# A change to a kernel

A Trainium2 kernel in Tile for eight cores. Each change is traced through the code before it is run; then its result is given, and at the end why.

## The inputs

From the reference program:

~~~python
D_MODEL = 2048
BATCH = 1
SEQ = 256
DEPTH = 2
N_MEM = 256
EPS = 1e-6
N_EVEN = (DEPTH + 1) // 2
N_ODD = DEPTH // 2
SB_HEADS = 4
SB_HEAD_DIM = 256
SB_WIDTH = SB_HEADS * SB_HEAD_DIM
SB_BLOCK = 128
SB_MASK_VALUE = -1e4
POOL_WINDOWS = (2, 4, 8, 16)
POOL_GROUPS = len(POOL_WINDOWS)
POOL_WIDTH = D_MODEL - SB_WIDTH
POOL_GROUP_DIM = POOL_WIDTH // POOL_GROUPS
EVEN_IN = 3 * SB_WIDTH + POOL_WIDTH
GLA_HEADS = 4
GLA_KEY_DIM = D_MODEL // 2
GLA_VAL_DIM = D_MODEL
GLA_HK = GLA_KEY_DIM // GLA_HEADS
GLA_HV = GLA_VAL_DIM // GLA_HEADS
GLA_GATE_RANK = 16
GLA_GATE_NORMALIZER = 16.0
GLA_CHUNK = 64
ODD_IN = 2 * GLA_KEY_DIM + 2 * GLA_VAL_DIM + GLA_GATE_RANK
X_HEADS = 4
X_HEAD_DIM = D_MODEL // X_HEADS
D_FF = -(-8 * D_MODEL // (3 * 256)) * 256
kernel_name = "stickbreak_pool_gla_hybrid_trunk"
F32 = jnp.float32
_drawn_inputs = setup_float32
def setup_float32(seed: int = 0) -> dict:
    key = jax.random.key(0)
    ks = jax.random.split(key, 20)
    def nrm(k, shape, fan_in):
        return jax.random.normal(k, shape, F32) * (fan_in ** -0.5)
    D = D_MODEL
    return {
        "x": jax.random.normal(ks[0], (BATCH, SEQ, D), F32),
        "mem": jax.random.normal(ks[1], (BATCH, N_MEM, D), F32),
        "norms": 1.0 + 0.1 * jax.random.normal(ks[2], (DEPTH, 6, D), F32),
        "mem_norm": 1.0 + 0.1 * jax.random.normal(ks[3], (D,), F32),
        "even_w_in": nrm(ks[4], (N_EVEN, D, EVEN_IN), D),
        "pool_w": nrm(ks[5], (N_EVEN, POOL_GROUPS, POOL_GROUP_DIM, POOL_GROUP_DIM), POOL_GROUP_DIM),
        "pool_scale": 1.0 + 0.1 * jax.random.normal(ks[6], (N_EVEN, POOL_WIDTH), F32),
        "even_w_out": nrm(ks[7], (N_EVEN, D, D), D),
        "odd_w_in": nrm(ks[8], (N_ODD, D, ODD_IN), D),
        "gla_gate_w": nrm(ks[9], (N_ODD, GLA_GATE_RANK, GLA_KEY_DIM), GLA_GATE_RANK),
        "gla_gate_b": 0.1 * jax.random.normal(ks[10], (N_ODD, GLA_KEY_DIM), F32),
        "gla_gnorm": 1.0 + 0.1 * jax.random.normal(ks[11], (N_ODD, GLA_HV), F32),
        "odd_w_out": nrm(ks[12], (N_ODD, GLA_VAL_DIM, D), GLA_VAL_DIM),
        "xattn_wq": nrm(ks[13], (DEPTH, D, D), D),
        "xattn_wk": nrm(ks[14], (DEPTH, D, D), D),
        "xattn_wv": nrm(ks[15], (DEPTH, D, D), D),
        "xattn_wo": nrm(ks[16], (DEPTH, D, D), D),
        "ffn_w_gate": nrm(ks[17], (DEPTH, D, D_FF), D),
        "ffn_w_up": nrm(ks[18], (DEPTH, D, D_FF), D),
        "ffn_w_down": nrm(ks[19], (DEPTH, D_FF, D), D_FF),
    }
def setup_float32(seed=0):
    import zlib
    import numpy as np
    out = dict(_drawn_inputs(seed))
    spreads = {}
    factors = {}
    for name, (base, spread) in spreads.items():
        noise = np.random.default_rng([zlib.crc32(name.encode()), seed]).standard_normal(out[name].shape)
        drawn = base * np.exp(spread * noise) if base else spread * noise
        out[name] = __import__('jax').numpy.asarray(drawn.astype(out[name].dtype))
    for name, factor in factors.items():
        out[name] = (out[name] * factor).astype(out[name].dtype)
    return out
def setup_inputs():
    return {k: jnp.asarray(v).astype(jnp.bfloat16) for k, v in setup_float32(0).items()}
~~~

## The kernel

This version passes the check below.

~~~python
import numpy as np
import concourse.bass as bass
from concourse import mybir
from concourse.replica_groups import get_cc_xor_peer_info
ALL = ("core_a", "core_b", "hbm")
BF = mybir.dt.bfloat16
F32 = mybir.dt.float32
ACTF = mybir.ActivationFunctionType
OP = mybir.AluOpType
ET = mybir.EngineType
D = 2048
EPS = 1e-6
GROUPS = [list(range(8))]
NEG = -1e4
NSLOT = 14
AHEAD = 0.6
WARM = 0.5
SET = "natural_log_exp_and_others"
BIG = 3e38
def input_shard_spec():
    col = (None, None, ALL)
    return {
        "x": col,
        "mem": col,
        "norms": col,
        "mem_norm": (ALL,),
        "even_w_out": col,
        "odd_w_out": col,
        "gla_gate_w": col,
        "gla_gate_b": (None, ALL),
        "gla_gnorm": (None, "hbm"),
        "pool_w": (None, ("core_a", "core_b"), None, None),
        "pool_scale": (None, ("core_a", "core_b")),
        "xattn_wq": col,
        "xattn_wk": col,
        "xattn_wv": col,
        "xattn_wo": col,
        "ffn_w_gate": col,
        "ffn_w_up": col,
        "ffn_w_down": (None, ALL, None),
    }
def _core_table():
    t = np.zeros((8, 128, 2 + 384), np.float32)
    q = np.arange(256)[None, :]
    k = np.arange(256)[:, None]
    for c in range(8):
        s = c % 2
        w = (2, 4, 8, 16)[c // 2]
        band = np.where((k <= q) & (k > q - w), 1.0 / np.minimum(q + 1, w), 0.0) - (k == q)
        t[c, :, 0] = 1 - s
        t[c, :, 1] = s
        t[c, :, 2:130] = s * band[:128, :128]
        t[c, :, 130:258] = s * band[:128, 128:]
        t[c, :, 258:386] = s * band[128:, 128:]
    return t
def Y(lat=0.0, *need, bulk=False):
    return lat, need, bulk
def kernel(tc, ins, outs):
    Kernel(tc, ins, outs).run()
class Kernel:
    def __init__(self, tc, ins, outs):
        self.tc, self.nc, self.ins, self.out = tc, tc.nc, ins, outs[0]
    def bc(self, dst, src, pattern, kind="repeat"):
        sem = self.sems.pop(0)
        inc = self.cc.remote_dma_broadcast_einops(dst, src, remote_sem=sem, **{kind: pattern})
        self.cc.wait_inc(sem, inc, acquire=[dst])
    def p2p(self, dst_of, src, acquire, own=False):
        sem = self.sems.pop(0)
        for arm in self.tc.SwitchCoreId([ET.Pool], n=128):
            par = arm.logical & 1
            p = get_cc_xor_peer_info(arm.logical, 1)
            self.cc.remote_dma(dst_of(par), src, remote_sem=sem, pid=p.peer_pid, routing_id=p.peer_routing_id, dma_engine_mask=p.peer_dma_mask)
            if own:
                self.cc.remote_dma(dst_of(par), src, remote_sem=sem, pid=arm.pa.pnc, routing_id=arm.pa.rid, dma_engine_mask=0xFFFF)
        self.cc.wait_inc(sem, 32 if own else 16, acquire=acquire)
    def bank(self):
        return self.pacc.tile([128, 512], F32, name="acc", tag="acc")
    def small(self, shape, dt=F32):
        return self.psm.tile(shape, dt, name="psm", tag="psm")
    SHARED = {(256, F32): ("f1", 8), (256, BF): ("b1", 6), (128, F32): ("fh", 6)}
    OWN = {"gr", "hsrc0", "hsrc1", "ssrc0", "ssrc1", "gss0", "gss1", "kt", "vt"}
    def wt(self, shape, name, dt=BF, bufs=2):
        n = int(np.prod(shape[1:]))
        own = name in self.OWN or (n, dt) not in self.SHARED or shape[0] != 128
        if own:
            return self.wk.tile(shape, dt, name=name, tag=name, bufs=bufs)
        tag, nb = self.SHARED[(n, dt)]
        return self.wk.tile(shape, dt, name=name, tag=tag, bufs=nb)
    def rep_b(self, ap, n):
        return ap.unsqueeze(1).to_broadcast([128, n, ap.shape[-1]])
    def mm(self, out, lhsT, rhs, start, stop):
        n = int(np.prod(rhs.shape[1:]))
        self.clock += n * (0.00208 if rhs.dtype == F32 else 0.00052)
        return self.nc.tensor.matmul(out, lhsT, rhs, start=start, stop=stop, skip_group_check=True)
    def run(self):
        tc, nc = self.tc, self.nc
        with (
            tc.sbuf_pool(name="const", bufs=1) as self.cp,
            tc.sbuf_pool(name="wts", bufs=1) as self.wp,
            tc.sbuf_pool(name="work", bufs=2) as self.wk,
            tc.tile_pool(name="pacc", bufs=4, space=bass.MemoryType.PSUM) as self.pacc,
            tc.tile_pool(name="psm", bufs=4, space=bass.MemoryType.PSUM) as self.psm,
        ):
            self.buffers()
            with tc.collective(replica_groups=GROUPS, shared_outs=[b[:] for b in self.shared], sems=72) as self.cc:
                self.sems = list(self.cc.sems)
                with tc.manual_schedule(engines={ET.PE, ET.Activation, ET.DVE, ET.Pool, ET.SP}):
                    self.body()
    def buffers(self):
        cp = self.cp
        self.shared = []
        def sh(shape, name, dt=BF):
            t = cp.tile(shape, dt, name=name)
            self.shared.append(t)
            return t
        self.hG = [sh([128, 8, 2, 128], f"hG{t}") for t in range(2)]
        self.oG = [sh([128, 8, 2, 128], f"oG{t}") for t in range(2)]
        flat = [o[:].rearrange("p r j f -> p (r j f)") for o in self.oG]
        self.rG = [[f[:, 1024 * j:1024 * j + 1024].rearrange("p (r f) -> p r f", r=8) for j in range(2)] for f in flat]
        self.mG = sh([128, 8, 2, 256], "mG")
        self.stG = [[sh([8, 128], f"stG{t}{g}", F32) for g in range(2)] for t in range(2)]
        self.stM = sh([8, 256], "stM", F32)
        self.qk = [sh([128, 2, 2, 128], f"qk{t}") for t in range(2)]
        self.xS = [sh([128, 256], f"xS{t}", F32) for t in range(2)]
        self.gS = [sh([128, (t + 1) * 128], f"gS{t}", F32) for t in range(2)]
        self.oS = [sh([1, 128], f"oS{t}", F32) for t in range(2)]
        self.stgen = [0, 0]
        self.cur_h = self.hG
    def consts(self):
        nc, cp, ins = self.nc, self.cp, self.ins
        g = nc.gpsimd
        self.ident = cp.tile([128, 128], BF, name="ident")
        g.memset(self.ident[:], 1.0)
        g.affine_select(out=self.ident[:], in_=self.ident[:], pattern=[[-1, 128]], compare_op=OP.is_equal, fill=0.0, base=0, channel_multiplier=1)
        self.ones_c = cp.tile([128, 1], BF, name="ones_c")
        g.memset(self.ones_c[:], 1.0)
        self.ones8 = cp.tile([8, 128], F32, name="ones8")
        g.memset(self.ones8[:], 1.0 / D)
        self.ones1 = cp.tile([1, 128], F32, name="ones1")
        g.memset(self.ones1[:], 1.0 / 512)
        self.eps = cp.tile([128, 1], F32, name="eps")
        g.memset(self.eps[:], EPS)
        self.onesf = cp.tile([128, 128], F32, name="onesf")
        g.memset(self.onesf[:], 1.0)
        self.tri = cp.tile([128, 128], F32, name="tri")
        g.affine_select(out=self.tri[:], in_=self.onesf[:], pattern=[[-1, 128]], compare_op=OP.is_ge, fill=0.0, base=0, channel_multiplier=1)
        self.cap = cp.tile([128, 256], F32, name="cap")
        g.memset(self.cap[:], BIG)
        g.affine_select(out=self.cap[:, 128:256], in_=self.cap[:, 128:256], pattern=[[1, 128]], compare_op=OP.is_gt, fill=NEG, base=0, channel_multiplier=-1)
        self.caus = cp.tile([128, 256], F32, name="caus")
        g.memset(self.caus[:], 1.0)
        g.affine_select(out=self.caus[:, 128:256], in_=self.caus[:, 128:256], pattern=[[1, 128]], compare_op=OP.is_ge, fill=0.0, base=0, channel_multiplier=-1)
        self.rst = cp.tile([128, 128], F32, name="rst")
        g.memset(self.rst[:], 1.0)
        g.memset(self.rst[:, 0:1], 0.0)
        g.memset(self.rst[:, 64:65], 0.0)
    def load_small(self):
        nc, cp, ins = self.nc, self.cp, self.ins
        pid = nc.sync.partition_id()
        self.pid = pid
        self.dmas = []
        self.arrive = {}
        self.loaded = 0.0
        self.xin = cp.tile([128, 2, 256], BF, name="xin")
        nc.sync.dma_start(out=self.xin[:], in_=ins["x"][0].rearrange("(t p) c -> p t c", p=128))
        rows = cp.tile([38, 128], BF, name="rows")
        nc.scalar.dma_start(out=rows[0:24, :], in_=ins["norms"].rearrange("l i (j p) -> (l i j) p", p=128))
        nc.scalar.dma_start(out=rows[24:26, :], in_=ins["mem_norm"].rearrange("(j p) -> j p", p=128))
        nc.scalar.dma_start(out=rows[26:28, :], in_=ins["gla_gnorm"].rearrange("o (j p) -> (o j) p", p=128))
        nc.sync.dma_start(out=rows[28:29, :], in_=ins["gla_gate_b"][:, :])
        nc.sync.dma_start(out=rows[29:31, :], in_=ins["pool_scale"].rearrange("o (j p) -> (o j) p", p=128))
        self.rows = rows
        self.memin = cp.tile([128, 2, 256], BF, name="memin")
        nc.sync.dma_start(out=self.memin[:], in_=ins["mem"][0].rearrange("(t p) c -> p t c", p=128))
        table = nc.inline_tensor(_core_table())
        self.ctab = cp.tile([128, 386], F32, name="ctab")
        nc.sync.dma_start(out=self.ctab[:], in_=table[bass.ds(pid, 1), :, :].rearrange("o p f -> (o p) f"))
    def slot(self, name):
        return self.wp.tile([128, 2048], BF, name=name, tag="w", bufs=NSLOT)
    def wdma(self, out, in_):
        d = self.nc.sync.dma_start(out=out, in_=in_)
        mb = int(np.prod(out.shape)) * 2 / 2**20
        left = AHEAD
        for prev, pmb in reversed(self.dmas):
            left -= pmb
            if left < 0:
                info = mybir.DependencyInfo(mybir.DependencyClass.Sync, mybir.DependencyReason.DATA)
                self.tc.add_manual_dep(d.ins, prev.ins.name, info, reason="few loads in flight")
                break
        self.dmas.append((d, mb))
        self.loaded += mb
    def eta(self):
        return 4.0 + 3.9 * self.loaded
    def load_w(self, name, src, n=256):
        per = 2048 // n
        res = []
        v = src.rearrange("(j p) c -> p j c", p=128)
        for i in range(16 // per):
            t = self.slot(f"{name}_{i}")[:].rearrange("p (j c) -> p j c", c=n)
            self.wdma(t, v[:, i * per:(i + 1) * per, :])
            res.append(t)
        self.arrive[name] = self.eta()
        return lambda k: res[k // per][:, k % per, :]
    def load_in0(self):
        off = (self.pid % 2) * 1024 + (self.pid // 2) * 256
        src = self.ins["even_w_in"][0]
        wa, self.win0v = [self.load_w(f"win0{i}", src[:, bass.ds(off + 2048 * i, 256)]) for i in range(2)]
        self.win0 = lambda k, c: wa(k)[:, 128 * c:128 * c + 128]
    def load_in1(self):
        nc, pid = self.nc, self.pid
        src = self.ins["odd_w_in"][0]
        self.w1a = self.cp.tile([128, 16, 16], BF, name="w1a")
        self.wdma(self.w1a[:], src[:, 6144:6160].rearrange("(j p) c -> p j c", p=128))
        self.gw = self.cp.tile([16, 128], BF, name="gw")
        nc.sync.dma_start(out=self.gw[:], in_=self.ins["gla_gate_w"][0])
        self.w1k = self.load_w("w1k", src[:, bass.ds(pid * 128 + 1024, 128)], 128)
        self.w1q = self.load_w("w1q", src[:, bass.ds(pid * 128, 128)], 128)
        self.w1v = self.load_w("w1v", src[:, bass.ds(pid * 256 + 2048, 256)])
        self.w1r = self.load_w("w1r", src[:, bass.ds(pid * 256 + 4096, 256)])
    def xw(self, which, l):
        return self.load_w(f"w{which}{l}", self.ins["xattn_w" + which][l])
    def load_up(self, l):
        nc, ins = self.nc, self.ins
        gs = []
        for i in range(8):
            t = self.wp.tile([128, 2, 1408], BF, name=f"wgu{i}", tag="gu", bufs=8)
            rs = slice(256 * i, 256 * i + 256)
            self.wdma(t[:, :, 0:704], ins["ffn_w_gate"][l, rs, :].rearrange("(j p) c -> p j c", p=128))
            self.wdma(t[:, :, 704:1408], ins["ffn_w_up"][l, rs, :].rearrange("(j p) c -> p j c", p=128))
            gs.append(t)
            self.arrive[f"gu{l}{i}"] = self.eta()
        return gs
    def load_down(self, l):
        nc, ins = self.nc, self.ins
        wd = []
        for i in range(6):
            t = self.slot(f"wd{i}")
            if i == 0:
                self.wdma(t[64:128, :], ins["ffn_w_down"][l, 0:64, :])
                self.wdma(t[0:64, :], ins["ffn_w_down"][l, 0:64, :])
            else:
                self.wdma(t[:], ins["ffn_w_down"][l, 128 * i - 64:128 * i + 64, :])
            wd.append(t)
        self.arrive[f"wd{l}"] = self.eta()
        return wd
    def prologue(self):
        nc, cp = self.nc, self.cp
        nc.scalar.preload_act_table_set(SET)
        pc = self.small([128, 38], BF)
        nc.tensor.transpose(pc[:, 0:31], self.rows[0:31, :], self.ident[0:31, 0:31])
        self.cols = cp.tile([128, 38], F32, name="cols")
        nc.vector.tensor_copy(out=self.cols[:, 0:31], in_=pc[:, 0:31])
    def prep_pool(self):
        nc, cp = self.nc, self.cp
        m0, m1 = self.ctab[:, 0:1], self.ctab[:, 1:2]
        self.poolw = cp.tile([128, 2, 256], BF, name="poolw")
        for a in range(2):
            nc.vector.tensor_scalar(out=self.poolw[:, a, :], in0=self.pw[:, a, :], scalar1=m1, scalar2=None, op0=OP.mult)
            ps = self.poolw[:, a, 128 * a:128 * a + 128]
            nc.vector.scalar_tensor_tensor(out=ps, in0=self.ident[:], scalar=m0, in1=ps, op0=OP.mult, op1=OP.add)
        self.oscale = cp.tile([128, 2], F32, name="oscale")
        nc.vector.tensor_scalar(out=self.oscale[:], in0=self.cols[:, 29:31], scalar1=m1, scalar2=m0, op0=OP.mult, op1=OP.add)
    def gcol(self, l, i, j):
        k = (l * 6 + i) * 2 + j
        return self.cols[:, k:k + 1]
    def stat_send(self, src_sq, dst, n=128, J=2):
        nc = self.nc
        row = self.small([1, n])
        for j in range(J):
            self.mm(row[:], self.ones_c[:], src_sq[:, j, :], j == 0, j == J - 1)
        rs = self.wt([1, n], f"srow{n}", F32, 2 if n == 128 else 1)
        nc.vector.tensor_copy(out=rs[:], in_=row[:])
        self.bc(dst, rs[:], "R p f -> S (R p) f")
    def rstd(self, psum, n, name, bufs=2):
        nc = self.nc
        r = self.wt([128, n], name, F32, bufs)
        nc.scalar.activation(out=r[:], in_=psum, func=ACTF.Ln, bias=self.eps[:])
        nc.scalar.activation(out=r[:], in_=r[:], func=ACTF.Exp, scale=-0.5)
        return r
    def rep_stat(self, st, n, name, bufs=2):
        ps = self.small([128, n])
        self.mm(ps[:], self.ones8[:], st, True, True)
        return self.rstd(ps[:], n, name, bufs=bufs)
    def col_stat(self, st, name):
        ps = self.small([128, 1])
        self.mm(ps[:], st, self.ones8[:, 0:1], True, True)
        return self.rstd(ps[:], 1, name)
    def next_st(self, t):
        g = self.stgen[t] % 2
        self.stgen[t] += 1
        return self.stG[t][g]
    def send_h(self, t, h):
        self.bc(self.hG[t][:], h, "R p j f -> S p R j f")
    def start_x(self, t):
        nc = self.nc
        ps = self.small([128, 2, 128], BF)
        for j in range(2):
            nc.tensor.transpose(ps[:, j, :], self.xin[:, t, 128 * j:128 * j + 128], self.ident[:])
        xs = self.cp.tile([128, 2, 128], F32, name=f"xs{t}")
        h = self.wt([128, 2, 128], f"hsrc{t}")
        for j in range(2):
            nc.vector.tensor_scalar(out=h[:, j, :], in0=ps[:, j, :], scalar1=self.gcol(0, 0, j), scalar2=None, op0=OP.mult)
        self.send_h(t, h[:])
        sq = self.wt([128, 2, 128], "sq")
        nc.scalar.activation(out=sq[:], in_=ps[:], func=ACTF.Square)
        nc.vector.tensor_copy(out=xs[:], in_=ps[:])
        self.xs[t] = xs
        st = self.next_st(t)
        self.cur_st[t] = st
        return lambda: self.stat_send(sq, st[:])
    def hk(self, t, k):
        return self.hG[t][:, k // 2, k % 2, :]
    def start_mem(self):
        nc = self.nc
        mt, sq = [self.wt([128, 8, 128], f"a2a{j}", bufs=1)[:, 0:4, :].rearrange("p (j h) f -> p j (h f)", j=2) for j in range(2)]
        for t in range(2):
            ps = self.small([128, 2, 128], BF)
            for j in range(2):
                nc.tensor.transpose(ps[:, j, :], self.memin[:, t, 128 * j:128 * j + 128], self.ident[:])
            nc.scalar.activation(out=sq[:, :, 128 * t:128 * t + 128], in_=ps[:], func=ACTF.Square)
            for j in range(2):
                nc.vector.tensor_scalar(out=mt[:, j, 128 * t:128 * t + 128], in0=ps[:, j, :], scalar1=self.cols[:, 24 + j:25 + j], scalar2=None, op0=OP.mult)
        self.bc(self.mG[:], mt, "R p j f -> S p R j f")
        self.stat_send(sq, self.stM[:], n=256)
    def mem_stat(self):
        nc = self.nc
        ps = self.small([128, 256])
        self.mm(ps[:], self.ones8[:], self.stM[:], True, True)
        self.rsm = self.cp.tile([128, 256], F32, name="rsm")
        nc.scalar.activation(out=self.rsm[:], in_=ps[:], func=ACTF.Ln, bias=self.eps[:])
        nc.scalar.activation(out=self.rsm[:], in_=self.rsm[:], func=ACTF.Exp, scale=-0.5)
        pc = self.small([128, 2])
        for i in range(2):
            self.mm(pc[:, i:i + 1], self.stM[:, 128 * i:128 * i + 128], self.ones8[:, 0:1], True, True)
        self.rsmc = self.cp.tile([128, 2], F32, name="rsmc")
        nc.scalar.activation(out=self.rsmc[:], in_=pc[:], func=ACTF.Ln, bias=self.eps[:])
        nc.scalar.activation(out=self.rsmc[:], in_=self.rsmc[:], func=ACTF.Exp, scale=-0.5)
    def filler(self):
        nc = self.nc
        yield Y(8.0)
        for l in range(2):
            w = self.W[f"wk{l}"]
            ps = self.bank()
            for c in range(2):
                for q in range(2):
                    yield Y(0, f"wk{l}", bulk=True)
                    for k in range(8 * q, 8 * q + 8):
                        self.mm(ps[:, 256 * c:256 * c + 256], w(k)[:, 128 * c:128 * c + 128], self.mG[:, k // 2, k % 2, :], k == 0, k == 15)
            if l == 0:
                self.mem_stat()
            kt = self.wt([128, 2, 256], "kt", bufs=2)
            nc.vector.tensor_tensor(out=kt[:], in0=ps[:].rearrange("p (c m) -> p c m", c=2), in1=self.rep_b(self.rsm[:], 2), op=OP.mult)
            self.kT[l] = kt
            self.event(f"kT{l}", 0.8)
            w = self.W[f"wv{l}"]
            ps = self.bank()
            for c in range(2):
                for q in range(2):
                    yield Y(0, f"wv{l}", bulk=True)
                    for k in range(8 * q, 8 * q + 8):
                        self.mm(ps[:, 256 * c:256 * c + 256], self.mG[:, k // 2, k % 2, 128 * c:128 * c + 128], w(k), k == 0, k == 15)
            v = self.wt([128, 2, 256], "vt", bufs=2)
            for c in range(2):
                nc.vector.tensor_scalar(out=v[:, c, :], in0=ps[:, 256 * c:256 * c + 256], scalar1=self.rsmc[:, c:c + 1], scalar2=None, op0=OP.mult)
            self.vm[l] = v
            self.event(f"vm{l}", 0.8)
    def finish(self, t, y, l, i, nxt):
        nc = self.nc
        xs = self.xs[t]
        sq = self.wt([128, 2, 128], "sq")
        nc.scalar.activation(out=sq[:], in_=y, func=ACTF.Square)
        yg = self.wt([128, 2, 128], "yg", F32)
        for j in range(2):
            nc.scalar.activation(out=yg[:, j, :], in_=y[:, j, :], func=ACTF.Copy, scale=self.gcol(l, i, j))
        yield Y(0.55)
        st = self.next_st(t)
        self.stat_send(sq, st[:])
        yield Y(1.7)
        rs = self.rep_stat(st[:], 128, "rsf")
        nc.vector.tensor_tensor(out=yg[:], in0=yg[:], in1=self.rep_b(rs[:], 2), op=OP.mult)
        if nxt is not None:
            nc.vector.tensor_tensor(out=xs[:], in0=xs[:], in1=yg[:], op=OP.add)
            h = self.wt([128, 2, 128], f"hsrc{t}")
            nc.vector.tensor_scalar(out=h[:, 0, :], in0=xs[:, 0, :], scalar1=self.gcol(*nxt, 0), scalar2=None, op0=OP.mult)
            nc.scalar.activation(out=h[:, 1, :], in_=xs[:, 1, :], func=ACTF.Copy, scale=self.gcol(*nxt, 1))
            self.send_h(t, h[:])
            sq2 = self.wt([128, 2, 128], "sq")
            nc.scalar.activation(out=sq2[:], in_=xs[:], func=ACTF.Square)
            yield Y(2.4)
            st2 = self.next_st(t)
            self.stat_send(sq2, st2[:])
            self.cur_st[t] = st2
            yield Y(1.3)
        else:
            o = self.wt([128, 2, 128], "obf")
            nc.vector.tensor_tensor(out=o[:], in0=xs[:], in1=yg[:], op=OP.add)
            yield Y(1.6)
            ps = self.small([128, 256], BF)
            for j in range(2):
                nc.tensor.transpose(ps[:, 128 * j:128 * j + 128], o[:, j, :], self.ident[:])
            ob = self.wt([128, 256], "ob")
            nc.vector.tensor_copy(out=ob[:], in_=ps[:])
            self.bc(self.oG[t][:], ob[:].rearrange("p (j f) -> p j f", j=2), "R p j f -> S p R j f")
            nc.sync.dma_start(out=self.out[0, 128 * t:128 * t + 128, :], in_=self.oG[t][:].rearrange("p r j f -> p (r j f)"))
    def send_o(self, t, o):
        self.bc(self.oG[t][:], o[:], "R p j f -> S p R j f")
    def out_proj(self, t, w):
        ps = self.small([128, 2, 128])
        for c in range(2):
            for k in range(16):
                self.mm(ps[:, c, :], w(k)[:, 128 * c:128 * c + 128], self.oG[t][:, k // 2, k % 2, :], k == 0, k == 15)
        return ps[:]
    def even(self, t):
        nc = self.nc
        yield Y(2.0, "win00", "win01")
        st = self.cur_st[t]
        ps = self.small([128, 2, 128])
        for c in range(2):
            for k in range(16):
                self.mm(ps[:, c, :], self.win0(k, c), self.hk(t, k), k == 0, k == 15)
        rs = self.rep_stat(st[:], 128, "rsp")
        A = self.wt([128, 2, 128], "A")
        nc.vector.tensor_tensor(out=A[:], in0=ps[:], in1=self.rep_b(rs[:], 2), op=OP.mult)
        self.p2p(lambda par: self.qk[t][:, par, :, :], A[:], [self.qk[t][:]], own=True)
        self.event(f"qk{t}", 2.2)
        if t == 0:
            self.prep_pool()
        yield Y(0)
        pv = self.small([128, 2, 128])
        for c in range(2):
            for k in range(16):
                self.mm(pv[:, c, :], self.win0v(k)[:, 128 * c:128 * c + 128], self.hk(t, k), k == 0, k == 15)
        vb = self.wt([128, 2, 128], "vb")
        nc.vector.tensor_tensor(out=vb[:], in0=pv[:], in1=self.rep_b(rs[:], 2), op=OP.mult)
        yield Y(0.6)
        pu = self.small([128, 256])
        for a in range(2):
            self.mm(pu[:], vb[:, a, :], self.poolw[:, a, :], a == 0, a == 1)
        V = self.cp.tile([128, 256], BF, name=f"V{t}")
        nc.scalar.activation(out=V[:], in_=pu[:], func=ACTF.Copy)
        self.Vt[t] = V
        yield Y(0, "qk0", f"qk{t}")
        nb = t + 1
        W = 128 * nb
        pz = self.small([128, 256])
        for b in range(nb):
            for j in range(2):
                self.mm(pz[:, 128 * b:128 * b + 128], self.qk[b][:, 1, j, :], self.qk[t][:, 0, j, :], j == 0, j == 1)
        cap = self.cap[:, 128 * (2 - nb):256]
        z = self.wt([128, 256], "z", F32)
        nc.vector.scalar_tensor_tensor(out=z[:, 0:W], in0=pz[:, 0:W], scalar=1.0 / 16, in1=cap, op0=OP.mult, op1=OP.min)
        az = self.wt([128, 256], "az", F32)
        nc.scalar.activation(out=az[:, 0:W], in_=z[:, 0:W], func=ACTF.Abs)
        nc.scalar.activation(out=az[:, 0:W], in_=az[:, 0:W], func=ACTF.Exp, scale=-1.0)
        nc.scalar.activation(out=az[:, 0:W], in_=az[:, 0:W], func=ACTF.Ln, bias=1.0)
        sp = self.wt([128, 256], "sp", F32)
        nc.vector.scalar_tensor_tensor(out=sp[:, 0:W], in0=z[:, 0:W], scalar=0.0, in1=az[:, 0:W], op0=OP.max, op1=OP.add)
        yield Y(2.4)
        pf = self.small([128, 256])
        for b in range(nb):
            o = pf[:, 128 * b:128 * b + 128]
            last = b == nb - 1
            self.mm(o, self.tri[:], sp[:, 128 * b:128 * b + 128], True, last)
            if not last:
                self.mm(o, self.onesf[:], sp[:, 128:256], False, True)
        nc.vector.tensor_tensor(out=z[:, 0:W], in0=z[:, 0:W], in1=pf[:, 0:W], op=OP.subtract)
        w = self.wt([128, 256], "w", F32)
        nc.scalar.activation(out=w[:, 0:W], in_=z[:, 0:W], func=ACTF.Exp)
        wb = self.wt([128, 256], "wb")
        nc.vector.scalar_tensor_tensor(
            out=wb[:, 0:W], in0=w[:, 0:W], scalar=self.ctab[:, 0:1], in1=self.ctab[:, 2 + 128 * t:2 + 128 * t + W], op0=OP.mult, op1=OP.add)
        yield Y(1.4)
        po = self.small([128, 2, 128])
        for j in range(2):
            for b in range(nb):
                self.mm(po[:, j, :], self.Vt[b][:, 128 * j:128 * j + 128], wb[:, 128 * b:128 * b + 128], b == 0, b == nb - 1)
        o = self.wt([128, 2, 128], "osrc")
        nc.vector.tensor_scalar(out=o[:, 0, :], in0=po[:, 0, :], scalar1=self.oscale[:, 0:1], scalar2=None, op0=OP.mult)
        nc.scalar.activation(out=o[:, 1, :], in_=po[:, 1, :], func=ACTF.Copy, scale=self.oscale[:, 1:2])
        self.send_o(t, o)
        yield Y(2.8, "wout0")
        def w0(k):
            r, j = k // 2, k % 2
            return self.W["wout0"](r + j if r % 2 == 0 else 8 + r - 1 + j)
        y = self.out_proj(t, w0)
        yield from self.finish(t, y, 0, 1, (0, 2))
    def xattn(self, t, l):
        nc = self.nc
        yield Y(0, f"wq{l}", f"kT{l}")
        wq = self.W[f"wq{l}"]
        ps = self.small([128, 2, 128])
        for c in range(2):
            for k in range(16):
                self.mm(ps[:, c, :], wq(k)[:, 128 * c:128 * c + 128], self.hk(t, k), k == 0, k == 15)
        rs = self.rep_stat(self.cur_st[t][:], 128, "rsp")
        q = self.wt([128, 2, 128], "q")
        nc.vector.scalar_tensor_tensor(out=q[:], in0=ps[:], scalar=512.0 ** -0.5, in1=self.rep_b(rs[:], 2), op0=OP.mult, op1=OP.mult)
        yield Y(1.2)
        s = self.small([128, 256])
        for c in range(2):
            self.mm(s[:], q[:, c, :], self.kT[l][:, c, :], c == 0, c == 1)
        ssrc = self.wt([128, 256], f"ssrc{t}", F32, 1)
        nc.vector.tensor_copy(out=ssrc[:], in_=s[:])
        self.p2p(lambda par: self.xS[t][:], ssrc[:], [self.xS[t][:]])
        yield Y(1.6)
        nc.vector.tensor_tensor(out=ssrc[:], in0=ssrc[:], in1=self.xS[t][:], op=OP.add)
        nm = self.wt([128, 1], "nm", F32)
        nc.vector.tensor_reduce(out=nm[:], in_=ssrc[:], axis=mybir.AxisListType.X, op=OP.max, negate=True)
        den = self.wt([128, 1], "den", F32)
        p = self.wt([128, 256], "p", F32)
        nc.scalar.activation(out=p[:], in_=ssrc[:], func=ACTF.Exp, bias=nm[:], accum_out=den[:])
        nc.vector.reciprocal(out=den[:], in_=den[:])
        pb = self.wt([128, 256], "pb")
        nc.vector.tensor_scalar(out=pb[:], in0=p[:], scalar1=den[:], scalar2=None, op0=OP.mult)
        yield Y(2.2, f"vm{l}")
        pt = self.small([128, 256], BF)
        for j in range(2):
            nc.tensor.transpose(pt[:, 128 * j:128 * j + 128], pb[:, 128 * j:128 * j + 128], self.ident[:])
        pT = self.wt([128, 2, 128], "pT")
        nc.vector.tensor_copy(out=pT[:], in_=pt[:].rearrange("p (j f) -> p j f", j=2))
        yield Y(0.5)
        po = self.small([128, 2, 128])
        for c in range(2):
            for b in range(2):
                self.mm(po[:, c, :], self.vm[l][:, b, 128 * c:128 * c + 128], pT[:, b, :], b == 0, b == 1)
        o = self.wt([128, 2, 128], "osrc")
        nc.vector.tensor_copy(out=o[:], in_=po[:])
        self.send_o(t, o)
        yield Y(2.4, f"wo{l}")
        y = self.out_proj(t, self.W[f"wo{l}"])
        yield from self.finish(t, y, l, 3, (l, 4))
    def ffn(self, t, l):
        nc = self.nc
        yield Y(0, f"gu{l}0", *([f"up{l}"] if t else []))
        wg, wd = self.W[f"gu{l}"], self.W[f"wd{l}"]
        rs = self.rep_stat(self.cur_st[t][:], 128, "rsff")
        banks = [self.bank() for _ in range(3)]
        for jg in range(8):
            if jg:
                yield Y(0, f"gu{l}{jg}", bulk=True)
            for m in range(11):
                for jj in range(2):
                    j = 2 * jg + jj
                    self.mm(banks[m // 4][:, 128 * (m % 4):128 * (m % 4) + 128], wg[jg][:, jj, 128 * m:128 * m + 128], self.hk(t, j), j == 0 and m % 4 == 0, j == 15)
        T = self.wt([128, 6, 128], "ffT", F32, 1)
        V = self.wt([128, 6, 128], "ffV", F32, 1)
        S = self.wt([128, 6, 128], "ffS", BF, 1)
        act = self.wt([128, 6, 128], "act")
        v = [b[:].rearrange("p (s q) -> p s q", s=4) for b in banks]
        self.event(f"up{l}", 2.0)
        nc.vector.memset(S[0:64, 0, :], 0.0)
        nc.vector.tensor_tensor(out=T[:, 0:4, :], in0=v[0], in1=self.rep_b(rs[:], 4), op=OP.mult)
        nc.vector.tensor_tensor(out=T[:, 4:6, :], in0=v[1][:, 0:2, :], in1=self.rep_b(rs[:], 2), op=OP.mult)
        nc.scalar.activation(out=S[64:128, 0:4, :], in_=T[0:64, 0:4, :], func=ACTF.Silu)
        nc.scalar.activation(out=S[0:64, 1:5, :], in_=T[64:128, 0:4, :], func=ACTF.Silu)
        nc.scalar.activation(out=S[64:128, 4:6, :], in_=T[0:64, 4:6, :], func=ACTF.Silu)
        nc.scalar.activation(out=S[0:64, 5, :], in_=T[64:128, 4, :], func=ACTF.Silu)
        nc.scalar.preload_act_table_set(SET)
        nc.vector.tensor_tensor(out=V[:, 0:3, :], in0=v[1][:, 1:4, :], in1=self.rep_b(rs[:], 3), op=OP.mult)
        nc.vector.tensor_tensor(out=V[:, 3:6, :], in0=v[2][:, 0:3, :], in1=self.rep_b(rs[:], 3), op=OP.mult)
        nc.vector.tensor_tensor(out=act[:, 0:4, :], in0=V[:, 0:4, :], in1=S[:, 0:4, :], op=OP.mult)
        nc.vector.tensor_tensor(out=act[:, 4:6, :], in0=V[:, 4:6, :], in1=S[:, 4:6, :], op=OP.mult)
        yield Y(4.5, f"wd{l}")
        for j in range(2):
            src = self.wt([128, 8, 128], f"a2a{j}", bufs=1)
            for half in range(2):
                ps = self.small([128, 512])
                for s in range(4):
                    ct = 2 * (4 * half + s) + j
                    for k in range(6):
                        self.mm(ps[:, 128 * s:128 * s + 128], wd[k][:, 128 * ct:128 * ct + 128], act[:, k, :], k == 0, k == 5)
                dst = src[:, 4 * half:4 * half + 4, :]
                pv = ps[:].rearrange("p (s q) -> p s q", s=4)
                if half == 0:
                    nc.scalar.activation(out=dst, in_=pv, func=ACTF.Copy)
                    yield Y(0, bulk=True)
                else:
                    nc.vector.tensor_copy(out=dst, in_=pv)
            self.bc(self.rG[t][j], src[:], "R p S f -> S p R f", kind="rearrange")
            if j == 0:
                yield Y(0, bulk=True)
        yield Y(2.6)
        ps = self.small([128, 2, 128])
        for j in range(2):
            for r in range(8):
                self.mm(ps[:, j, :], self.ident[:], self.rG[t][j][:, r, :], r == 0, r == 7)
        yield from self.finish(t, ps[:], l, 5, (1, 0) if l == 0 else None)
    def odd(self, t):
        nc = self.nc
        yield Y(0, "w1k", "w1q")
        st = self.cur_st[t]
        pa = self.small([16, 128])
        for k in range(16):
            self.mm(pa[:], self.w1a[:, k, :], self.hk(t, k), k == 0, k == 15)
        rs = self.rep_stat(st[:], 128, "rsp")
        rs1 = self.col_stat(st[:], "rs1")
        a = self.wt([16, 128], "ga")
        nc.vector.tensor_tensor(out=a[:], in0=pa[:], in1=rs[0:16, :], op=OP.mult)
        pqk = self.small([128, 2, 128])
        for i, w in enumerate((self.w1k, self.w1q)):
            for k in range(16):
                self.mm(pqk[:, i, :], w(k), self.hk(t, k), k == 0, k == 15)
        pg = self.small([128, 128])
        self.mm(pg[:], self.gw[:], a[:], True, True)
        u = self.wt([128, 128], "gu", F32)
        nc.vector.tensor_scalar(out=u[:], in0=pg[:], scalar1=self.cols[:, 28:29], scalar2=-1.0, op0=OP.add, op1=OP.mult)
        e = self.wt([128, 128], "ge", F32)
        nc.scalar.activation(out=e[:], in_=u[:], func=ACTF.Abs)
        nc.scalar.activation(out=e[:], in_=e[:], func=ACTF.Exp, scale=-1.0)
        nc.scalar.activation(out=e[:], in_=e[:], func=ACTF.Ln, bias=1.0)
        qk = self.wt([128, 2, 128], "gqk", F32)
        nc.vector.tensor_tensor(out=qk[:], in0=pqk[:], in1=self.rep_b(rs[:], 2), op=OP.mult)
        kk, qq = qk[:, 0, :], qk[:, 1, :]
        nc.vector.scalar_tensor_tensor(out=u[:], in0=u[:], scalar=0.0, in1=e[:], op0=OP.max, op1=OP.add)
        nc.vector.tensor_scalar(out=u[:], in0=u[:], scalar1=-1.0 / 16, scalar2=None, op0=OP.mult)
        b = self.wt([128, 128], "gb", F32)
        nc.vector.tensor_tensor_scan(out=b[:], data0=self.rst[:], data1=u[:], initial=0.0, op0=OP.mult, op1=OP.add)
        bn = b[:].rearrange("p (n l) -> p n l", n=2)
        d = self.wt([128, 2, 128], "gd", F32)
        nc.vector.tensor_tensor(out=d[:, 0, :].rearrange("p (n l) -> p n l", n=2), in0=bn, in1=bn[:, :, 32:33].to_broadcast([128, 2, 64]), op=OP.subtract)
        nc.vector.tensor_tensor(out=d[:, 1, :].rearrange("p (n l) -> p n l", n=2), in0=bn, in1=bn[:, :, 63:64].to_broadcast([128, 2, 64]), op=OP.subtract)
        E = self.wt([128, 4, 128], "gE", F32, 1)
        nc.scalar.activation(out=E[:, 0, :], in_=d[:, 0, :], func=ACTF.Exp)
        nc.scalar.activation(out=E[:, 1, :], in_=d[:, 0, :], func=ACTF.Exp, scale=-1.0)
        nc.scalar.activation(out=E[:, 2, :], in_=b[:], func=ACTF.Exp)
        nc.scalar.activation(out=E[:, 3, :], in_=d[:, 1, :], func=ACTF.Exp, scale=-1.0)
        G = {}
        for nm, src, i in (("qi", qq, 0), ("ki", kk, 1), ("qx", qq, 2), ("ks", kk, 3)):
            o = self.wt([128, 128], "g" + nm + str(t), bufs=1)
            if nm[0] == "q":
                nc.vector.scalar_tensor_tensor(out=o[:], in0=src, scalar=1.0 / 16, in1=E[:, i, :], op0=OP.mult, op1=OP.mult)
            else:
                nc.vector.tensor_tensor(out=o[:], in0=src, in1=E[:, i, :], op=OP.mult)
            G[nm] = o
        dec = self.wt([128, 2], f"gdec{t}", F32, 1)
        nc.scalar.activation(out=dec[:], in_=b[:].rearrange("p (n l) -> p n l", n=2)[:, :, 63], func=ACTF.Exp)
        G["dec"] = dec
        self.gla[t] = G
        if t == 1:
            P = self.gla[0]
            kc = self.wt([128, 128], "gkc", bufs=1)
            nc.vector.tensor_scalar(out=kc[:, 0:64], in0=P["ks"][:, 0:64], scalar1=P["dec"][:, 1:2], scalar2=None, op0=OP.mult)
            nc.vector.tensor_copy(out=kc[:, 64:128], in_=P["ks"][:, 64:128])
            qc = self.wt([128, 128], "gqc", bufs=1)
            nc.vector.tensor_copy(out=qc[:, 0:64], in_=G["qx"][:, 0:64])
            nc.vector.tensor_scalar(out=qc[:, 64:128], in0=G["qx"][:, 64:128], scalar1=dec[:, 0:1], scalar2=None, op0=OP.mult)
        start = self.clock
        yield Y(0, "w1v", bulk=True)
        pv = self.small([128, 256])
        for k in range(16):
            self.mm(pv[:], self.hk(t, k), self.w1v(k), k == 0, k == 15)
        V = self.cp.tile([128, 256], BF, name=f"gv{t}")
        nc.vector.tensor_scalar(out=V[:], in0=pv[:], scalar1=rs1[:], scalar2=None, op0=OP.mult)
        G["v"] = V
        yield Y(0, "w1r", bulk=True)
        pr = self.small([128, 2, 128])
        for c in range(2):
            for k in range(16):
                self.mm(pr[:, c, :], self.w1r(k)[:, 128 * c:128 * c + 128], self.hk(t, k), k == 0, k == 15)
        yield Y(max(0.0, start + 6.5 - self.clock))
        ps = self.small([128, 256])
        o0 = 128 * t
        self.mm(ps[0:64, o0:o0 + 64], G["ki"][:, 0:64], G["qi"][:, 0:64], True, True)
        self.mm(ps[0:64, o0 + 64:o0 + 128], G["ks"][:, 0:64], G["qx"][:, 64:128], True, True)
        self.mm(ps[64:128, o0 + 64:o0 + 128], G["ki"][:, 64:128], G["qi"][:, 64:128], True, True)
        if t == 1:
            self.mm(ps[:, 0:128], kc[:], qc[:], True, True)
        ss = self.wt([128, 256], f"gss{t}", F32, 1)
        nc.gpsimd.memset(ss[64:128, o0:o0 + 64], 0.0)
        if t == 1:
            nc.vector.tensor_copy(out=ss[:, 0:128], in_=ps[:, 0:128])
        nc.vector.tensor_copy(out=ss[0:64, o0:o0 + 128], in_=ps[0:64, o0:o0 + 128])
        nc.vector.tensor_copy(out=ss[64:128, o0 + 64:o0 + 128], in_=ps[64:128, o0 + 64:o0 + 128])
        W = 128 * (t + 1)
        self.p2p(lambda par: self.gS[t][:], ss[:, 0:W], [self.gS[t][:]])
        r = self.wt([128, 2, 128], "gr", F32)
        nc.vector.tensor_tensor(out=r[:], in0=pr[:], in1=self.rep_b(rs[:], 2), op=OP.mult)
        sg = self.wt([128, 2, 128], "gsg", F32)
        nc.scalar.activation(out=sg[:], in_=r[:], func=ACTF.Exp, scale=-1.0)
        nc.scalar.activation(out=sg[:], in_=sg[:], func=ACTF.Ln, bias=1.0)
        nc.scalar.activation(out=sg[:], in_=sg[:], func=ACTF.Exp, scale=-1.0)
        for c in range(2):
            nc.vector.scalar_tensor_tensor(out=r[:, c, :], in0=r[:, c, :], scalar=self.cols[:, 26 + c:27 + c], in1=sg[:, c, :], op0=OP.mult, op1=OP.mult)
        yield Y(2.0)
        sm = self.wt([128, 256], "gsm", F32)
        nc.vector.tensor_tensor(out=sm[:, 0:W], in0=ss[:, 0:W], in1=self.gS[t][:], op=OP.add)
        sb = self.wt([128, 256], "gsb")
        nc.vector.tensor_tensor(out=sb[:, 0:W], in0=sm[:, 0:W], in1=self.caus[:, 256 - W:256], op=OP.mult)
        yield Y(0.8)
        po = self.small([128, 2, 128])
        for c in range(2):
            for i in range(t + 1):
                self.mm(po[:, c, :], self.gla[i]["v"][:, 128 * c:128 * c + 128], sb[:, 128 * i:128 * i + 128], i == 0, i == t)
        sq = self.wt([128, 2, 128], "sq")
        nc.scalar.activation(out=sq[:], in_=po[:], func=ACTF.Square)
        og = self.wt([128, 2, 128], "og", F32)
        yield Y(0.6)
        row = self.small([1, 128])
        for j in range(2):
            self.mm(row[:], self.ones_c[:], sq[:, j, :], j == 0, j == 1)
        rw = self.wt([1, 128], f"orow{t}", F32, 1)
        nc.vector.tensor_copy(out=rw[:], in_=row[:])
        self.p2p(lambda par: self.oS[t][:], rw[:], [self.oS[t][:]])
        nc.vector.tensor_tensor(out=og[:], in0=po[:], in1=r[:], op=OP.mult)
        yield Y(1.6)
        rep = self.small([128, 128])
        self.mm(rep[:], self.ones1[:], rw[:], True, False)
        self.mm(rep[:], self.ones1[:], self.oS[t][:], False, True)
        rso = self.rstd(rep[:], 128, "rso")
        o = self.wt([128, 2, 128], "osrc")
        nc.vector.tensor_tensor(out=o[:], in0=og[:], in1=self.rep_b(rso[:], 2), op=OP.mult)
        self.send_o(t, o)
        yield Y(3.2, "wout1")
        y = self.out_proj(t, self.W["wout1"])
        yield from self.finish(t, y, 1, 1, (1, 2))
    def half(self, t):
        for l in range(2):
            yield from (self.even(t), self.odd(t))[l]
            yield from self.xattn(t, l)
            yield from self.ffn(t, l)
    def event(self, name, lat):
        self.arrive[name] = self.clock + lat
    def keep_warm(self, gap):
        n = int((gap - 0.4) * WARM / 0.07)
        if n <= 0:
            return
        ps = self.small([128, 512])
        for i in range(n):
            self.nc.tensor.matmul(ps[:, 0:128], self.ident[:], self.ident[:], start=True, stop=True, skip_group_check=True)
    def drive(self, streams):
        inf = float("inf")
        live = []
        for g in streams:
            live.append([g, 0.0, (), False])
        for s in live:
            lat, s[2], s[3] = next(s[0])
            s[1] = self.clock + lat
        while live:
            best = None
            for n, s in enumerate(live):
                start = max([self.clock, s[1]] + [self.arrive.get(d, inf) for d in s[2]])
                key = (max(start - self.clock - 0.25, 0.0), s[3], n)
                if best is None or key < best[0]:
                    best = (key, s, start)
            _, s, start = best
            assert start < inf, "a stream waits for nothing"
            self.keep_warm(start - self.clock)
            self.clock = start
            try:
                lat, s[2], s[3] = next(s[0])
                s[1] = self.clock + lat
            except StopIteration:
                live.remove(s)
    def body(self):
        self.xs, self.cur_st, self.gla, self.kT, self.vm, self.Vt, self.W = {}, {}, {}, {}, {}, {}, {}
        self.clock = 5.0
        self.load_small()
        self.consts()
        W = self.W
        self.load_in0()
        W["wk0"], W["wv0"] = self.xw("k", 0), self.xw("v", 0)
        self.pw = self.cp.tile([128, 2, 256], BF, name="pw")
        self.wdma(self.pw[:], self.ins["pool_w"][0, 0].rearrange("(a p) d -> p a d", p=128))
        W["wout0"] = self.load_w("wout0", self.ins["even_w_out"][0])
        W["wq0"], W["wo0"] = self.xw("q", 0), self.xw("o", 0)
        W["gu0"] = self.load_up(0)
        W["wk1"], W["wv1"] = self.xw("k", 1), self.xw("v", 1)
        W["wd0"] = self.load_down(0)
        self.load_in1()
        W["wout1"] = self.load_w("wout1", self.ins["odd_w_out"][0])
        W["gu1"] = self.load_up(1)
        W["wq1"], W["wo1"] = self.xw("q", 1), self.xw("o", 1)
        W["wd1"] = self.load_down(1)
        self.prologue()
        a = self.start_x(0)
        a()
        b = self.start_x(1)
        b()
        self.start_mem()
        self.drive([self.half(0), self.half(1), self.filler()])
~~~

## The check

Each version is built for the chip and then run in the instruction-level simulator with its race detector on. The run must end, and the outputs must be finite and agree with the reference within bounds. A version can fail by a data race, a semaphore race, a deadlock, NaN or inf, wrong values, a read of memory that it has not written, or a refusal by the build. The simulator fills memory that was never written with NaN and refuses most reads of bytes that still belong to an earlier tile. Tile gives a tile its slot at its first write; tiles of one tag take their slots in the order in which the code first writes them, while other ready work may be reordered; a deadlock over slots is found when the kernel is built.

## Change 1, to the kernel above

~~~diff
--- before.py
+++ after.py
@@ -65,14 +65,21 @@
         inc = self.cc.remote_dma_broadcast_einops(dst, src, remote_sem=sem, **{kind: pattern})
         self.cc.wait_inc(sem, inc, acquire=[dst])
     def p2p(self, dst_of, src, acquire, own=False):
-        sem = self.sems.pop(0)
+        sem, done = self.sems.pop(0), self.sems.pop(0)
+        n = 32 if own else 16
         for arm in self.tc.SwitchCoreId([ET.Pool], n=128):
             par = arm.logical & 1
             p = get_cc_xor_peer_info(arm.logical, 1)
-            self.cc.remote_dma(dst_of(par), src, remote_sem=sem, pid=p.peer_pid, routing_id=p.peer_routing_id, dma_engine_mask=p.peer_dma_mask)
+            self.cc.remote_dma(dst_of(par), src, remote_sem=sem, local_sem=done, pid=p.peer_pid, routing_id=p.peer_routing_id, dma_engine_mask=p.peer_dma_mask)
             if own:
-                self.cc.remote_dma(dst_of(par), src, remote_sem=sem, pid=arm.pa.pnc, routing_id=arm.pa.rid, dma_engine_mask=0xFFFF)
-        self.cc.wait_inc(sem, 32 if own else 16, acquire=acquire)
+                self.cc.remote_dma(dst_of(par), src, remote_sem=sem, local_sem=done, pid=arm.pa.pnc, routing_id=arm.pa.rid, dma_engine_mask=0xFFFF)
+        self.cc.wait_inc(sem, n, acquire=acquire)
+        self.sent.append((done, n, src))
+        if len(self.sent) > 2:
+            self.settle()
+    def settle(self):
+        done, n, src = self.sent.pop(0)
+        self.cc.wait_inc(done, n, acquire_for_writing=[src], block_collective=True)
     def bank(self):
         return self.pacc.tile([128, 512], F32, name="acc", tag="acc")
     def small(self, shape, dt=F32):
@@ -102,7 +109,7 @@
             tc.tile_pool(name="psm", bufs=4, space=bass.MemoryType.PSUM) as self.psm,
         ):
             self.buffers()
-            with tc.collective(replica_groups=GROUPS, shared_outs=[b[:] for b in self.shared], sems=72) as self.cc:
+            with tc.collective(replica_groups=GROUPS, shared_outs=[b[:] for b in self.shared], sems=84) as self.cc:
                 self.sems = list(self.cc.sems)
                 with tc.manual_schedule(engines={ET.PE, ET.Activation, ET.DVE, ET.Pool, ET.SP}):
                     self.body()
@@ -159,6 +166,7 @@
         pid = nc.sync.partition_id()
         self.pid = pid
         self.dmas = []
+        self.sent = []
         self.arrive = {}
         self.loaded = 0.0
         self.xin = cp.tile([128, 2, 256], BF, name="xin")
@@ -758,9 +766,9 @@
         self.consts()
         W = self.W
         self.load_in0()
-        W["wk0"], W["wv0"] = self.xw("k", 0), self.xw("v", 0)
         self.pw = self.cp.tile([128, 2, 256], BF, name="pw")
         self.wdma(self.pw[:], self.ins["pool_w"][0, 0].rearrange("(a p) d -> p a d", p=128))
+        W["wk0"], W["wv0"] = self.xw("k", 0), self.xw("v", 0)
         W["wout0"] = self.load_w("wout0", self.ins["even_w_out"][0])
         W["wq0"], W["wo0"] = self.xw("q", 0), self.xw("o", 0)
         W["gu0"] = self.load_up(0)
@@ -778,3 +786,5 @@
         b()
         self.start_mem()
         self.drive([self.half(0), self.half(1), self.filler()])
+        while self.sent:
+            self.settle()
~~~

### Trace

1. The hunks, in order.
 - `p2p` pops two semaphores, `sem` and `done`. Both `remote_dma` calls gain `local_sem=done`. The triple `(done, n, src)` is queued on `self.sent`, and once three entries are queued the oldest goes to `settle`.
 - `settle` is new: `wait_inc(done, n, acquire_for_writing=[src], block_collective=True)`.
 - The collective asks for `sems=84` in place of 72.
 - `self.sent = []` is added in `load_small`.
 - The `pw` load moves before the loads of `wk0` and `wv0`.
 - `body` ends with `while self.sent: self.settle()`.

2. Do 84 semaphores suffice? `start_x` takes two per half, 4 in all, and `start_mem` takes 2. Per half, `even` takes 1 p2p + 1 `send_o` + 3 in `finish` = 5, and `xattn` takes 5 in each layer. `ffn` takes 2 + 3 = 5 in layer 0, and 2 + 1 + 1 = 4 in layer 1. `odd` takes 2 p2p + 1 + 3 = 6. That is 5+5+5+6+5+4 = 30 per half, so 66 in all, under the old 72. The p2p calls number 1 + 2 + 2 = 5 per half, 10 in all, so 76 are needed of 84. The list cannot run empty.

3. Are the semaphore values right? Each `done` belongs to one p2p call. A single copy is waited for at 16. With `own=True` two copies share `done` and the wait is for 32, the total of both, so no partial count meets it. The Trainium skill warns that an intermediate value does not say which bytes have moved; here only full totals are used. Each `done` is waited for at its full total, so no semaphore race shows.

4. Is `sent` defined before the first `p2p`? `load_small` runs first in `body`, and `p2p` is reached only under `drive`. It is.

5. Order of the sends. Each half sends `A`, `ssrc` (layer 0), `ss`, `rw`, `ssrc` (layer 1). With the halves close together, sends 1 and 2 are A0 and A1, and send 3 is ssrc0 of layer 0, whose push makes the length three and settles A0. Send 4 settles A1. Send 5, probably gss0, settles ssrc0. Send 10 settles send 8, and the loop at the end settles 9 and 10. Every `done` is waited for once.

6. Does late settling deadlock over slots? `A` is `[128, 2, 128]` BF, not in `OWN`, so it has tag `b1` with 6 slots. A0 now stays live until send 3. Between them come A1, vb0, vb1, wb0, wb1, osrc0, `sq` and so on, and then `q`. Slots come from a free pool, so A0 and A1 hold two and four circulate. Each half carries about one pending `b1` tile over a yield (`vb`, then `wb`, then `sq`, then `q`), so two held plus two pending plus a new one is 5 of 6. It fits.

7. Tags with one buffer: `ssrc0` is first written again in layer 1. Between its two sends the same half pushes `ss` and `rw`, so the `rw` push has settled the layer 0 `ssrc` at the latest. The same holds for `ssrc1`. `gss0`, `gss1`, `orow0` and `orow1` are used once each. No cycle is found.

8. Can `block_collective=True` hang the Pool queue? The wait in `settle` is for a copy issued two sends earlier, whose source was ready and whose destination, where reused (`xS`), was read by the peer well before. Nothing issued after the wait is needed for that copy to end. No cycle shows in the printed lines.

9. Who writes a source between its send and its `settle`? `A` is only read after `bc`-like use in `p2p`. `ss` is read into `sm`, a separate tile: `out=sm[:, 0:W], in0=ss[:, 0:W]`. `rw` is read only by the matmul into `rep`. `ssrc` differs: after `self.p2p(lambda par: self.xS[t][:], ssrc[:], ...)` comes `nc.vector.tensor_tensor(out=ssrc[:], in0=ssrc[:], in1=self.xS[t][:], op=OP.add)`, which overwrites the source in place.

10. What orders that write after the outgoing read of `ssrc`? The DVE add waits for `xS[t]`, through `wait_inc(sem, 16, acquire=[self.xS[t][:]])`. That `sem` is raised by the peer's copy into this core. It says the peer's data has landed here, and nothing of this core's own copy, which runs on its own DMA queues. The Trainium skill says DMA completion is known only from the full semaphore count, and that nothing orders DMAs across engines.

11. The count that proves this core's read is over is `done`, and it is now the kernel's to wait for. For ssrc0 of layer 0 (send 3) that wait stands in the push of send 5, in `odd`; the in-place add stands one yield after send 3. For the last `ssrc` tiles the wait stands in the loop after `drive`, long after the add. `acquire_for_writing=[src]` hands over the right to write only there. So each of the four adds into `ssrc` precedes its release.

12. Could the builder still track the source read by itself? The kernel before, with no `local_sem`, had the same in-place add and passed, so the read was covered there by some means not printed. Whether that cover remains once `local_sem` is given is not in the printed lines. The new argument and `acquire_for_writing` read as moving the duty to the kernel, and no printed wait then covers the add.

13. The moved `pw` load: `pw` is a `const` tile, not of tag `w`, and `prep_pool` reads it later. The `w` order is the same (win0 4, wk0 2, wv0 2, wout0 2, wq0 2, wo0 2 = 14). `wk0` arrives about 0.125 MiB × 3.9 = 0.5 later in the model, which shifts only the interleaving.

14. Weighing: the semaphore count, the totals, the slots and the moved load close. What stays open is the DVE add into `ssrc` while the remote copy may still read it, with `done` waited for only afterwards. The forecast is a data race on `ssrc`, first met in `xattn` of layer 0; the remaining doubt is whether the builder keeps its own tracking beside `local_sem`.

Verdict before the run: it fails with a data race (chance of passing: 36 in 100).

### Result

The version failed with a data race.

~~~text
concourse.bass_interp.WorkerRaceCondition: Worker process crashed during simulation: 3 (exit code 1), 4 (exit code 1), 5 (exit code 1)
Worker 3 raised bass_rust.RaceCondition: Single-core race (core 2)
WRITE(ssrc0_1424) without proper synchronization with prior op READ(ssrc0_1424) that updates collective_18_88 to 16, but this WRITE only waited on collective_18_88 >= 0. The prior op reads the source of core 2's remote-DMA group 18: 1 of 1 directions arrived; core 3 semaphore 118: arrival value 16, this WRITE is ordered after 0 (semaphore values counted in increments since the start of the program). The prior op is SDMA packets on hostgen queue block 1 (after this core's REBASE #1) engines 0,1,2,3,4,5,6,7,8,9,10,11,12,13,14,15 (#18 on engine 0).
Prior Instruction I-1433 :  PL RemoteDMAHostgenTriggerAnt wait:S[monotonic_255]>=R[Pool_monotonic_255_cnt] out=[dt.float32@xS0_121_set:[[256, 128], [1, 256]]] in=[dt.float32@ssrc0_1424_set:[[256, 128], [1, 256]]] local_sem_update=SyncUpdate(sync_type='semaphore', id=119, ant_name='collective_18_88', update_mode='sem-add-imm', update_value=16, update_reg=None) dma_engine_masks=[65535] alu_ops=[0] n_srcs=[1] n_dsts=[1] dst_core_ids=[7] dst_routing_ids=[0] dst_write_sems=[118] dst_write_sem_names=['collective_17_88'] src_core_ids=[256] src_read_sems=[256] src_read_sem_names=['']  layer=timed_kern [cut]
Current Instruction I-1570 : DVE TensorTensor wait:S[DVE_88]>=47 out=[dt.float32@ssrc0_1424_set:[[256, 128], [1, 256]]] in=[dt.float32@ssrc0_1424_set:[[256, 128], [1, 256]], dt.float32@xS0_121_set:[[256, 128], [1, 256]]] op=AluOpType.add  update:S[DVE_88]++1 layer=timed_kernel
Prior Instruction Traceback:
File "kernel.py", line 59, in kernel
Kernel(tc, ins, outs).run()
File "kernel.py", line 115, in run
self.body()
File "kernel.py", line 788, in body
self.drive([self.half(0), self.half(1), self.filler()])
File "kernel.py", line 758, in drive
lat, s[2], s[3] = nex
~~~

## Trying a fix

Steps 9 to 11 found it: prior I-1433 is core 2's send of `ssrc0_1424`, whose read raises `collective_18_88` to 16; current I-1570 is the in-place DVE add, ordered after 0. The sum needs its own tile. `A`, `ss` and `rw` are not rewritten after sending.

~~~diff
--- before.py
+++ after.py
@@ -512,10 +512,11 @@
         self.p2p(lambda par: self.xS[t][:], ssrc[:], [self.xS[t][:]])
         yield Y(1.6)
-        nc.vector.tensor_tensor(out=ssrc[:], in0=ssrc[:], in1=self.xS[t][:], op=OP.add)
+        ssum = self.wt([128, 256], "ssum", F32)
+        nc.vector.tensor_tensor(out=ssum[:], in0=ssrc[:], in1=self.xS[t][:], op=OP.add)
         nm = self.wt([128, 1], "nm", F32)
-        nc.vector.tensor_reduce(out=nm[:], in_=ssrc[:], axis=mybir.AxisListType.X, op=OP.max, negate=True)
+        nc.vector.tensor_reduce(out=nm[:], in_=ssum[:], axis=mybir.AxisListType.X, op=OP.max, negate=True)
         den = self.wt([128, 1], "den", F32)
         p = self.wt([128, 256], "p", F32)
-        nc.scalar.activation(out=p[:], in_=ssrc[:], func=ACTF.Exp, bias=nm[:], accum_out=den[:])
+        nc.scalar.activation(out=p[:], in_=ssum[:], func=ACTF.Exp, bias=nm[:], accum_out=den[:])
         nc.vector.reciprocal(out=den[:], in_=den[:])
         pb = self.wt([128, 256], "pb")
~~~

The add now only reads `ssrc`, beside the copy's read, and the layer 1 write of `ssrc` comes after the `settle` of layer 0 in code order. The new tile shares tag `f1`, so it adds no space; it and `p` take two of 8 slots, and both end before the next yield. The remaining risk is a hidden second race, on reuse of a sent tile's slot or on `xS`, whose ordering is unchanged. A pass is likely. Chance of passing: 83 in 100.

The patched version passed the check.

The patched version passed, though it was not run on a chip. The patch cures the fault: no later write touches a sent `ssrc` before its `settle` in code order. All of change 1 stays, with no added `wait_inc`; one more `f1` slot is in use for a short time, and Tile orders its reuse like that of any other slot. The code shows no other in-place write of a sent tile.

## Why change 1 failed

The rule is settled from the tools' source: a count declared with `wait_inc` binds this core's later accesses of the buffers it names, not earlier ones, and for `acquire_for_writing=`, of those accesses, only later writes. The `block_collective=True` in `settle` also makes it a Pool wait that holds this collective's later sends, signals and waits, but it does not hold a DVE write issued before it. A write that the code has issued before the `settle` is not ordered by it.

In the kernel before change 1, the same add stood without `local_sem`. Likely the builder guarded the source itself there; those lines are not printed.

A chip could be harmed too: the Trainium skill says that a DMA's end is known only from the full completion count, so a late read could send the sum.

The trace in hindsight. The forecast was right. Steps 9 to 11 decided it. The recounts hold: 66 + 10 = 76 of 84 semaphores, and 14 `w` slots.

Step 8 is false in "for a copy issued two sends earlier": the closing loop settles send 9 one send later and send 10 with no send after it.

Step 6's "about one pending" was an estimate, and step 12 rested on left-out builder lines. The result settles step 12's doubt: nothing else ordered the add once `local_sem` was given. The patched version left `A` in its shared `b1` slot and passed, so the check found no fault in that reuse.

To carry over. When a remote copy is given a `local_sem`, check that the wait for it names the source and is declared before every later write of the source that nothing else orders after the read. The peer's arrival at this core does not prove that this core's own source has been read.
